# A change to a kernel

A Trainium2 kernel in raw Bass. Each change is traced through the code before it is run; then its result is given, and at the end why.

## The inputs

From the reference program:

~~~python
D_MODEL = 1024
BATCH = 1
SEQ = 512
DEPTH = 2
DN_HEADS = 4
DN_DK = 128
DN_DV = 128
DN_CONV = 4
DN_CHUNK = 64
DN_WIDTH = DN_HEADS * DN_DV
POOL_WINDOWS = (2, 4, 8, 16)
POOL_GROUP = 128
POOL_WIDTH = POOL_GROUP * len(POOL_WINDOWS)
SA_HEADS = 4
SA_HEAD_DIM = 128
SA_WIDTH = SA_HEADS * SA_HEAD_DIM
IDX_HEADS = 4
IDX_DIM = 64
TOPK_MAX = 256
Q_BLOCK = 128
ROPE_THETA = 10000.0
NORM_EPS = 1e-6
N_BRANCH = 3
BRANCH_WIDTH = 512
SPLIT_SIZES = (DN_WIDTH, DN_WIDTH, DN_WIDTH, DN_WIDTH, DN_HEADS, DN_HEADS,
               POOL_WIDTH, POOL_WIDTH,
               SA_WIDTH, SA_WIDTH, SA_WIDTH, SA_WIDTH, IDX_HEADS * IDX_DIM, IDX_DIM, IDX_HEADS,
               N_BRANCH * D_MODEL)
IN_WIDTH = sum(SPLIT_SIZES)
DEPTH_2 = 1
N_HEADS = 8
N_KV = 2
HEAD_DIM = 64
HPG = N_HEADS // N_KV
NSA_WIDTH = N_HEADS * HEAD_DIM
KV_WIDTH = N_KV * HEAD_DIM
ROPE_DIM = HEAD_DIM // 4
ROPE_THETA_2 = 500000.0
CMP_BLOCK = 32
CMP_STRIDE = 16
SLC_BLOCK = 64
N_SLC = 16
WINDOW = 512
def setup_inputs(seed=0):
    out = dict(first_inputs(seed))
    for name, value in second_inputs(seed + 1).items():
        if name != "x":
            out[name + "_2"] = value
    return out
def setup_inputs(seed=0):
    import zlib
    import numpy as np
    out = dict(_drawn_inputs(seed))
    spreads = {}
    factors = {'gate_b': 8.0,
     'dn_onorm': 5.524,
     'q_norm': 8.0,
     'k_norm': 8.0,
     'norm1_w_2': 8.0,
     'q_norm_w_2': 8.0,
     'k_norm_w_2': 21.816,
     'phi_k_pos_2': 64.0,
     'phi_v_pos_2': 194.68,
     'conv_b_2': 11.097,
     'lru_ba_2': 64.0,
     'lru_bx_2': 47.536,
     'norm2_w_2': 19.763}
    for name, (base, spread) in spreads.items():
        noise = np.random.default_rng([zlib.crc32(name.encode()), seed]).standard_normal(out[name].shape)
        drawn = base * np.exp(spread * noise) if base else spread * noise
        out[name] = jnp.asarray(drawn.astype(out[name].dtype))
    for name, factor in factors.items():
        out[name] = (out[name] * factor).astype(out[name].dtype)
    return out
~~~

## The kernel

This version passes the check below. Parts that the changes do not touch are left out, as marked.

~~~python
import math
from contextlib import ExitStack
import numpy as np
import concourse.bass as bass
from concourse import mybir
F32 = mybir.dt.float32
F32R = mybir.dt.float32r
ACT = mybir.ActivationFunctionType
ALU = mybir.AluOpType
AXX = mybir.AxisListType.X
T = 512
D = 1024
NK = 8
NEG = -1.0e30
MARK = -3.0e38
# ... lines 16 to 22 stand in the diff
RATES = (0.81, 0.764, 0.509, 0.8, 0.906)
def rows_and_gates():
    out = [("gate", 4)]
    for c in range(8):
        out += [("row", c), ("gate", 5 + 2 * c), ("gate", 6 + 2 * c)]
    return out + [("gate", j) for j in range(21, 24)]
def plan():
    out = []
    for l in range(2):
        out += [("gq", l, j) for j in range(4)]
# ... lines 33 to 36 left out
        out += [gate[i] if kind == "gate" else ("p", l, 3080 + 128 * i) for kind, i in rows_and_gates()]
# ... lines 38 to 64 left out
def pack_units(I):
# ... lines 66 to 72 left out
    for n, key in enumerate(keys):
        kind = key[0]
# ... lines 75 to 89 left out
        elif kind in ("gq", "oq", "q2q", "o2q", "f1q"):
# ... lines 91 to 115 left out
        self.at, self.parts, self.n = {}, [], 0
# ... lines 117 to 119 left out
        self.at[name] = (self.n, self.n + a.shape[1])
# ... lines 121 to 172 left out
    at, n = {}, 0
# ... lines 174 to 181 left out
        at[name] = (n, n + k)
        n += k
    return at, n
def pack_columns(I):
    at, n = column_names()
# ... lines 187 to 207 left out
    swapped = np.concatenate([np.arange(8, 16), np.arange(8), np.arange(16, 64)])
# ... lines 209 to 219 left out
    def then_inc(self, sem, n=1):
        return self
NOTHING = Nothing()
SHARED = {
# ... lines 224 to 230 left out
    "act_rows": "sum_hi qk_hi q2_hi k2_hi pl_p qk_sq qk_r q2_sq q2_r k2_sq k2_r conv_0 conv2_0 conv_th zc_a pl_a ga_a gelu_a rec_a",
    "act_attend": "sel_r sp_e ns_e cm_e gs_a",
    "act_compress": "cg_a ck_sq ck_r",
# ... lines 234 to 240 stand in the diff
    "dve_sums": "acc acc2 f_sq",
}
SEM_OF = {step: name for name, steps in SHARED.items() for step in steps.split()}
class Counts:
    def __init__(self, nc, stack):
        self.nc, self.stack, self.counting = nc, stack, True
        self.sems, self.n, self.value, self.used = {}, {}, {}, set()
    def sem(self, step):
        name = SEM_OF.get(step, step)
        if name not in self.sems:
            assert self.counting, name
            self.sems[name] = self.stack.enter_context(self.nc.semaphore("s_" + name))
        return self.sems[name]
    def turn(self, name, *key):
        self.sem(name)
        if self.counting:
            self.n[name] = self.n.get(name, 0) + 1
            assert (name, key) not in self.value, (name, key)
            self.value[(name, key)] = self.n[name]
    def sig(self, name, *key, by=1):
        s = self.sem(name)
        if not name.startswith("free"):
            of = SEM_OF.get(name, name)
            self.n[of] = self.n.get(of, 0) + by
            if self.counting:
                assert (name, key) not in self.value, (name, key)
                self.value[(name, key)] = self.n[of]
        if self.counting:
            assert (name, key) not in self.used, (name, key)
            self.used.add((name, key))
        assert (name, key) in self.value, (name, key)
        return s, by
    def dma(self, name, *key):
        return self.sig(name, *key, by=16)
    def at(self, name, *key):
        return (None, 0) if self.counting else (self.sem(name), self.value[(name, key)])
# ... lines 277 to 284 left out
    def wait_ge(self, sem, value):
        if self.e is not None and self.passed.get(sem.name, 0) < value:
            self.passed[sem.name] = value
            self.e.wait_ge(sem, value)
    def dma(self, out, in_):
        return NOTHING if self.e is None else self.e.dma_start(out, in_)
class Vec(Lane):
    def tt(self, out, a, b, op):
        return NOTHING if self.e is None else self.e.tensor_tensor(out, a, b, op)
# ... lines 294 to 300 left out
        return NOTHING if self.e is None else self.e.scalar_tensor_tensor(out=out, in0=a, scalar=s, in1=b, op0=op0, op1=op1)
# ... lines 302 to 339 left out
    def mm(self, out, lhsT, rhs, start, stop, share=False):
        return NOTHING if self.e is None else self.e.matmul(out, lhsT, rhs, start=start, stop=stop, skip_group_check=share)
# ... lines 342 to 347 left out
    for _ in main:
# ... lines 349 to 379 left out
def idle(n):
    for _ in range(n):
        yield
# ... lines 383 to 389 left out
def build(nc, units, consts, tabA, tabB, cols, poolw, lruw, phi1, phi2, x_in, x_out, cpack, apack, bpack):
# ... lines 391 to 394 left out
    names, _ = column_names()
    ctx = ExitStack()
    bk = Counts(nc, ctx)
    sig, dma, at, nth = bk.sig, bk.dma, bk.at, bk.nth
# ... lines 399 to 402 left out
    banks = [ctx.enter_context(nc.psum_tensor(f"bank{i}", [128, 512], F32)) for i in range(8)]
# ... lines 404 to 406 left out
    col = sb("col", [128, cols.shape[1]])
    colx = sb("colx", [128, 96])
    hh, hl = sb("hh", [128, 8, T], F32R), sb("hl", [128, 8, T], F32R)
# ... lines 410 to 412 left out
    tmp = [sb(f"tmp{i}", [128, T]) for i in range(4)]
    NS, AHEAD = 3, 3
    stage = [sb(f"st{i}", [128, U]) for i in range(NS)]
    wh = [sb(f"wh{i}", [128, U], F32R) for i in range(NS)]
    wl = [sb(f"wl{i}", [128, U], F32R) for i in range(NS)]
# ... lines 418 to 426 left out
    qk_d = nc.dram_tensor("qk", [128, 8, T], F32).ap()
# ... lines 428 to 432 left out
    xts = {"in": sb("xt_in", [128, 8, T], stack=xstack)}
    layer = []
    for l in range(2):
        L = Tiles()
# ... lines 437 to 439 left out
        L.yA = sb(f"yA{l}", [128, 4, T], stack=lay)
        L.bias3 = sb(f"bias{l}", [128, 256 + 384 + 512], stack=lay)
        L.wi = sb(f"wi{l}", [128, 4, 4], stack=lay)
        L.qi, L.ki = sb(f"qi{l}", [128, 2, T], stack=dn), sb(f"ki{l}", [128, T], stack=dn)
        L.rw = sb(f"rw{l}", [128, T], stack=dn)
        L.tpc = sb(f"tpc{l}", [128, 2, 4, 4], stack=dn)
        L.gcol = sb(f"gcol{l}", [128, 2, 4, 4], stack=dn)
        L.egl = sb(f"egl{l}", [128, 4, 4], stack=dn)
        L.qf, L.kf, L.vf = [sb(f"{n}f{l}", [128, 4, T], stack=dn) for n in "qkv"]
        L.hb2 = sb(f"hb{l}", [128, 24], stack=dn)
        L.aT = sb(f"aT{l}", [128, 4, 4, 128], stack=dtmp)
        L.lT = sb(f"lT{l}", [128, 4, 4, 128], stack=dtmp)
        L.kd = L.lT
        L.ik, L.iks = [L.lT[:, c, :, :].rearrange("p a b -> p (a b)") for c in range(2)]
        L.X0 = sb(f"X0{l}", [128, 4, 4, 128], stack=dtmp)
        L.vn, L.Sx = L.X0[:, 0, :, :], [L.X0[:, 1 + i, :, :] for i in range(2)]
        L.XT0 = sb(f"XT0{l}", [128, 4, 4, 128], stack=dtmp)
        L.Y = [sb(f"Y{e}{l}", [128, T], stack=dtmp) for e in range(2)]
        L.ER = sb(f"ER{l}", [128, 4, T], stack=dtmp)
        L.E, L.R = [L.ER[:, e, :] for e in range(2)], [L.ER[:, 2 + e, :] for e in range(2)]
        kv = sb(f"kv{l}", [128, 4, T], stack=dtmp)
        L.kb, L.vb = [kv[:, e, :] for e in range(2)], [kv[:, 2 + e, :] for e in range(2)]
        L.M, L.inv = kv[:, 0:2, :].rearrange("p a (j i) -> p (a j) i", i=32), kv[:, 2:4, :]
        L.X, L.XT = L.inv[:, 0, :].rearrange("p (i c) -> p i c", c=16), L.inv[:, 1, :].rearrange("p (c i) -> p c i", i=32)
        L.aa4 = L.E + L.R
        L.aa4k = [L.aT[:, c, :, :].rearrange("p a b -> p (a b)") for c in range(4)]
        L.m8s = sb(f"m8s{l}", [128, 8], stack=dtmp)
        L.scs = sb(f"scs{l}", [128, T], stack=dtmp)
        L.cdiag = sb(f"cdiag{l}", [128, 128], stack=dtmp)
        L.sqh, L.sql = [sb(f"{n}{l}", [128, T], F32R, stack=dtmp) for n in ("sqh", "sql")]
# ... lines 470 to 473 left out
        L.rwr = sb(f"rwr{l}", [128, T], F32R, stack=dr)
        sb(f"dr_small{l}", [128, 80], stack=dr)
        sb(f"dr_q{l}", [128, 4, T], stack=dr)
        L.kfr, L.vfr = [sb(f"{n}fr{l}", [128, 4, T], F32R, stack=dr) for n in "kv"]
        dr.close()
        lr = ExitStack()
        L.Lxr = [sb(f"Lxr{l}{i}", [128, T], F32R, stack=lr) for i in range(3)]
        lr.close()
        L.Lx = [sb(f"Lx{l}{i}", [128, T], stack=p3) for i in range(3)]
        L.qs, L.ks = [sb(f"{n}{l}", [128, 4, T], stack=p3) for n in ("qs", "ks")]
        sb(f"gapa{l}", [128, 80], stack=p3)
        L.acc = sb(f"acc{l}", [128, 8, T], stack=p3)
        L.cdg = sb(f"cdg{l}", [128, 128], stack=p3)
        L.pw = sb(f"pw{l}", [128, 4, 128], stack=p3)
        L.m8 = sb(f"m8{l}", [128, 16], stack=p3)
        L.st2 = sb(f"stat{l}", [128, 8], stack=p3)
        L.gt = [sb(f"gt{l}0", [128, T], stack=p3)]
        sb(f"gapy{l}", [128, 104], stack=p3)
        L.yh, L.yl = [sb(f"{n}{l}", [128, 4, T], F32R, stack=p3) for n in ("yh", "yl")]
        L.vs, L.zc = [sb(f"{n}{l}", [128, 4, T], stack=p3) for n in ("vs", "zc")]
        L.Px = sb(f"Px{l}", [128, 5 * 384], stack=p3)
# ... lines 495 to 497 left out
        L.mh, L.ml = [sb(f"{n}{l}", [128, 8, T], F32R, stack=p4) for n in ("mh", "ml")]
# ... lines 499 to 501 left out
        xts[l] = sb(f"xt{l}", [128, 8, T], stack=xstack)
    xstack.close()
    b2, comp, m3 = ExitStack(), ExitStack(), ExitStack()
    q2 = sb("q2", [128, 4, T], stack=b2)
    k2 = sb("k2", [128, 2, T], stack=b2)
# ... lines 507 to 514 left out
    oh, ol = [sb(n, [128, 8, T], F32R, stack=ov) for n in ("oh", "ol")]
# ... lines 516 to 562 left out
    def K(name, i=0, rows=slice(0, 128)):
        return col[rows, names[name][0] + i:names[name][0] + i + 1]
# ... lines 565 to 570 left out
    sq4 = lambda i: slice(128 * i, 128 * i + 128)
    R0, R1, R2, R3 = slice(0, 4), slice(32, 36), slice(64, 68), slice(96, 100)
    Q4 = [slice(32 * q, 32 * q + 32) for q in range(4)]
    order = [8 * n + m for n in (1, 0, 2) for m in range(8)]
    bias_at = (0, 0, 256, 640)
    norm_of = {"in": "norm0", 0: "norm1", "A": "nrmA", "B": "nrmB"}
    feeds = {"in": "n0", 0: "n1", "A": "nA", "B": "nB"}
    blocks4 = [(h, b) for h in range(4) for b in range(4)]
    heads2 = [(b, j, c, 2 if b < 2 else 1) for b in range(4) for j in range(2) for c in range(0, 4, 2 if b < 2 else 1)]
    ends2 = {n: (b, j) for n, (b, j, c, w) in enumerate(heads2) if c + w == 4}
    sC5 = sC.rearrange("p (g b c n) -> p g b c n", g=2, b=4, c=4)
# ... lines 582 to 588 stand in the diff
        return done(*key, k // 2) if k % 2 else at("pass", *key, k)
    def norm_sum(w):
        return banks[5] if w == "in" else nacc
    def row_tiles(c):
        return tmp[c % 2], pad[c % 2][:, 16:16 + T], (nacc, nr)[c % 2]
    def conv_tiles(c):
        return tmp[2 - 2 * (c % 2)], tmp[3 - 2 * (c % 2)]
# ... lines 596 to 599 left out
    tile_of = {what: i for i, what in enumerate(rows_and_gates())}
    def gate_bank(j):
        return tile_of["gate", j] % 2 if j >= 4 else j
    def row_bank(c):
        return tile_of["row", c] % 2
    def gate_key(l, j):
        return "p", l, 5452 + 1024 * (1, 0, 2)[j // 8] + 128 * (j % 8)
    def low(g, k):
        return at("hl_pool", g, k) if g[0] == "n" and k % 4 == 3 else at("hl", g, k)
    def merged(l, n, m):
        return at(f"free{m % 4}", "br", l, n, m) if n == 1 else at("acc", l, n, m)
    def tensor_program(e):
        pe = Ten(e)
        used, held = [0], [()] * 8
        def take(*key):
            n = used[0]
            assert keys[n] == key, (keys[n], key)
            used[0] += 1
            pe.wait_ge(*at("lo", n))
            return n
# ... lines 620 to 632 left out
        def tile(key, b, free, g):
            n = take(*key)
            o = bank(b, *free)
            for k in range(8):
                pe.wait_ge(*low(g, k))
                t = prod3(o, n, sq4(k), hh[:, k, :], hl[:, k, :], k == 0, k == 7)
                if k == 3:
                    yield
            t.then_inc(*sig("unit", n))
        def quad(key, frees, ready, xh, xl, after_k=None, then=None):
            start = 0
            if key == ("gq", 0):
                n, start = used[0], 1
                used[0] += 1
# ... lines 647 to 649 left out
                pe.wait_ge(*at("xh", "in", 0))
                for b in range(4):
                    pe.mm(banks[b][:], wh[n % NS][:, sq4(b)], xh[:, 0, :], True, False)
                pe.wait_ge(*ready(0))
                for b in range(4):
                    pe.mm(banks[b][:], wh[n % NS][:, sq4(b)], xl[:, 0, :], False, False)
                pe.wait_ge(*at("lo_first"))
# ... lines 657 to 666 stand in the diff
                        bank(b, *frees[b])
                    w = slice(512 * (k % 2) + 128 * b, 512 * (k % 2) + 128 * b + 128)
                    t = prod3(banks[b][:], n, w, xh[:, k, :], xl[:, k, :], k == 0, k == 7)
                    if k == 7 and b < 3:
                        t.then_inc(*sig("quad", *key, b))
                t.then_inc(*(sig("unit", n) if k % 2 else sig("pass", *key, k)))
                if k == after_k:
                    then()
        def norm(w, frees):
            def total():
# ... lines 677 to 680 left out
                else:
                    pe.wait_ge(*at("sum_lo", w))
                    summed(bank(7, "norm", w), onesr[:], tmpr[0][:], tmpr[1][:]).then_inc(*sig("norm_mm", w))
            quad(quads[w], frees, lambda k: at("xl", w, k), *raw[w], turn_of[w], total)
# ... lines 685 to 694 left out
        def proj(l):
            g = f"n{l}"
            def row(c):
                yield
                yield
                pe.wait_ge(*at("qk_lo", l, c))
                summed(bank(3, "qk_mean", l, c), meanr[:], layer[l].sqh[:], layer[l].sql[:]).then_inc(*sig("qk_mean", l, c))
# ... lines 702 to 1044 left out
        def nsa():
# ... lines 1046 to 1064 left out
            def turned(n):
                b, j, c, w = u[n]
                for g in range(2):
                    o = bank(5 + g, "ns_p", n, g)
                    pe.wait_ge(*at("ns_n", n, g))
                    for i in range(b + 1):
                        for k in range(w):
                            x = 128 * (b + 1) * k + 128 * i
                            t = pe.tr(o[:, sq4(w * i + k)], Ln2r[2 * (n % 2) + g][:, x:x + 128], identr[:])
                    t.then_inc(*sig("ns_t", n, g))
# ... lines 1075 to 1109 left out
        def merge3():
            for mp in range(4):
                n = take("nup", mp)
                for j in range(2):
# ... lines 1114 to 1118 left out
                    t.then_inc(*(sig("nup", m) if j == 0 else sig("unit", n)))
        def ffn():
            for half in range(2):
# ... lines 1122 to 1124 left out
                for m in range(8):
                    o = bank(m % 4, "f2", half, m)
                    for jj in range(2):
# ... lines 1128 to 1131 left out
                        t.then_inc(*sig("unit", n))
# ... lines 1133 to 1145 left out
        for _ in proj2():
# ... lines 1147 to 1153 left out
    def scalar_program(e):
        ac = Act(e)
        used, split = [0], [0]
        def ahead(n):
            while split[0] < min(n, n_units):
                u = split[0]
                split[0] += 1
                ac.wait_ge(*at(f"st{u % NS}", u))
                if u >= NS:
                    ac.wait_ge(*at("unit", u - NS))
                ac.cp(wh[u % NS][:], stage[u % NS][:]).then_inc(*sig("hi", u))
        def take(*key):
            n = used[0]
            assert keys[n] == key, (keys[n], key)
            used[0] += 1
            ahead(n + AHEAD)
        def tile(key):
            take(*key)
            yield
# ... lines 1173 to 1176 left out
        def raw_high(w, k):
            ac.act(raw[w][0][:, k, :], xts[w][:, k, :], ACT.Identity, K(norm_of[w], k), 0.0).then_inc(*sig("xh", w, k))
        def square(w, k):
            x = xts[w][:, k, :]
            if k == 0:
                ac.act(norm_sum(w)[:], x, ACT.Square, D ** -0.5).then_inc(*sig("sq", w, 0))
            else:
                if k > 4:
                    ac.wait_ge(*at("nacc", w, k - 4))
                ac.act(tmp[k % 4][:], x, ACT.Square, D ** -0.5).then_inc(*sig("sq", w, k))
        def norm(w):
            key, g = quads[w], feeds[w]
            rooted, split_k = False, 0
            if w != "in":
                ac.wait_ge(*at("nacc", w, 7))
                ac.cp(tmpr[0][:], nacc[:]).then_inc(*sig("sum_hi", w))
            for j in range(5):
                if j < 4:
# ... lines 1195 to 1201 stand in the diff
                    ac.act(banks[7][:], nr[:], ACT.Exp, -0.5).then_inc(*sig("nrb", w))
                    ac.act(nr[:], nr[:], ACT.Exp, -0.5).then_inc(*sig("nr", w))
                    rooted = True
                while rooted and split_k < 2 * j:
# ... lines 1206 to 1208 left out
                    ac.cp(hh[:, k, :], tmp[k % 4][:]).then_inc(*sig("hh", g, k))
                    split_k += 1
            ahead(used[0] + AHEAD)
        def halve(g, out, acc, m):
            ac.act(out[:, m, :], acc[:, m, :], ACT.Copy, 0.5).then_inc(*sig("hh", g, m))
        def gate(l, j):
            n, m, g, b = (1, 0, 2)[j // 8], j % 8, gate_at(j), gate_bank(j)
            bias = layer[l].hb2[:, 8 * n + m:8 * n + m + 1]
            if j < 4:
                ac.wait_ge(*at(f"free{j}", "gate", l, j))
                ac.act(tmp[g][:], tmp[g][:], ACT.Tanh, 0.5, bias).then_inc(*sig("gate0", l, j))
            else:
                ac.act(tmp[g][:], banks[b][:], ACT.Tanh, 0.5, bias).then_inc(*sig(f"free{b}", "gate", l, j))
        def front1(l):
            L = layer[l]
# ... lines 1224 to 1227 left out
            for c in range(12):
# ... lines 1229 to 1234 left out
                else:
                    ac.wait_ge(*at("conv_v", l, c - 2, 4))
# ... lines 1237 to 1245 left out
                if c >= 4:
                    f, h = c // 4 - 1, c % 4
                    ac.wait_ge(*at("conv_v", l, c - 4, 4))
                    ac.act((L.aa4, L.aa4k)[f][h][:], (L.qf, L.kf)[f][:, h, :], ACT.Square, 0.5).then_inc(*sig("dn_sq", l, f, h))
        def proj(l):
            def index_q(c):
                x = row_tiles(c)[0]
                if c == 0:
                    ac.wait_ge(*at("conv_v", l, 11, 4))
# ... lines 1255 to 1257 left out
            def row(c):
                b, (x, _, x2) = row_bank(c), row_tiles(c)
                ac.wait_ge(*done("p", l, 3080 + 128 * c))
                if c < 2:
                    ac.wait_ge(*at("qi", l, c))
                else:
                    ac.wait_ge(*at(f"spill{c % 2}", "qk", l, c - 2))
                ac.cp(x[:], banks[b][:]).then_inc(*sig(f"free{b}", "qk", l, c))
                ac.wait_ge(*at(f"free{b}", "qk", l, c))
                ac.act(x2[:], x[:], ACT.Square).then_inc(*sig("qk_sq", l, c))
                if c > 0:
                    ac.wait_ge(*at("qk_mean", l, c - 1))
                ac.act(layer[l].sqh[:], x[:], ACT.Square).then_inc(*sig("qk_hi", l, c))
                yield
                yield
                ac.wait_ge(*at("qk_mean", l, c))
                rnorm(x2[:], banks[3][:], 3, ("qk_mean", l, c), "qk_r", l, c)
                yield
            def gate_of(j):
                ac.wait_ge(*done(*gate_key(l, j)))
                ac.wait_ge(*(at("conv_v", l, 11, 4) if j < 6 else at(f"spill{gate_at(j)}", "gate", l, j - 2)))
# ... lines 1279 to 1627 left out
        def nsa():
# ... lines 1629 to 1633 left out
            for n in range(len(u) + 3):
# ... lines 1635 to 1642 left out
                if 2 <= n <= len(u) + 1:
                    b, j, c, w = u[n - 2]
                    if n == 2:
                        ac.wait_ge(*at("ol", 7))
# ... lines 1647 to 1674 left out
        def squares_high(half, j):
            ac.wait_ge(*at("f_sq", half, j))
            ac.wait_ge(*(done("f2", 1, 7) if half == 1 else done("f1q", 3)))
            ac.cp(fh[:, j, :], tmp[j % 4][:]).then_inc(*sig("fh", half, j))
        def ffn():
            for half in range(2):
                for j in range(16):
                    r = tmp[j % 4]
# ... lines 1683 to 1695 left out
                        ac.dma(x_out[:, m, :], xt2[:, m, :]).then_inc(*dma("out", m))
            ac.wait_ge(*nth("out", 16 * 8))
        ac.tables()
# ... lines 1699 to 1718 stand in the diff
            weave(proj(l), (delta(l), RATES[0]), (select(l), RATES[1]))
            weave(front3(l), (sparse(l), RATES[2]))
            ac.wait_ge(*done("br", l, 0, 3))
            ac.wait_ge(*at("free7", "C", l, 3))
            pair(l, 2, 3, layer[l].zc[:, 3, :])
            for _ in merge(l, 2):
                pass
            out(("o", l), l)
        lam = col[:, names["lam"][0]:names["lam"][1]]
# ... lines 1728 to 1732 left out
        norm("A")
        for _ in proj2():
# ... lines 1735 to 1738 left out
        out(("o2",), "B")
        norm("B")
        ffn()
    def vector_program(e):
        dv = Vec(e)
        def low_half(out, src, high, feed, k):
            dv.wait_ge(*at("hh", feed, k))
            dv.tt(out, src, high.bitcast(F32), ALU.subtract).then_inc(*sig("hl", feed, k))
        def square(w, k):
            if k > 0:
# ... lines 1749 to 1752 left out
                dv.tt(nacc[:] if k == 7 else a[:], a[:], tmp[k % 4][:], ALU.add).then_inc(*sig("nacc", w, k))
        def raw_low(w, k):
            dv.wait_ge(*at("xh", w, k))
            dv.stt(raw[w][1][:, k, :], xts[w][:, k, :], K(norm_of[w], k), raw[w][0][:, k, :].bitcast(F32), ALU.mult, ALU.subtract).then_inc(*sig("xl", w, k))
        def norm(w):
            x, g = xts[w], feeds[w]
            if w != "in":
                dv.wait_ge(*at("sum_hi", w))
                dv.tt(tmpr[1][:], nacc[:], tmpr[0][:].bitcast(F32), ALU.subtract).then_inc(*sig("sum_lo", w))
            dv.wait_ge(*at("nrb", w))
            for k in range(9):
                if k < 8:
                    if k >= 4:
                        dv.wait_ge(*at("hh", g, k - 4))
                        dv.wait_ge(*low(g, k - 4))
                    dv.stt(tmp[k % 4][:], x[:, k, :], K(norm_of[w], k), banks[7][:], ALU.mult, ALU.mult).then_inc(*sig("hb", w, k))
# ... lines 1769 to 1771 left out
        def halve(g, low, high, acc, m):
            dv.wait_ge(*at("hh", g, m))
            dv.stt(low[:, m, :], acc[:, m, :], 0.5, high[:, m, :].bitcast(F32), ALU.mult, ALU.subtract).then_inc(*sig("hl", g, m))
        def rope(out, src, rotated, s1, cos, sin, free, name, *key):
            dv.tt(s1, rotated, sin, ALU.mult).then_inc(*sig(*free))
            dv.tt(out, src, cos, ALU.mult).then_inc(*sig("rope", name, *key))
            dv.wait_ge(*at(*free))
            dv.wait_ge(*at("rope", name, *key))
            dv.tt(out, out, s1, ALU.add).then_inc(*sig(name, *key))
        def index(out, x, xs, swapped, name, *key):
            dv.wait_ge(*swapped)
            dv.tt(out, x[:], TA("cosI"), ALU.mult).then_inc(*sig("rope", name, *key, 0))
            dv.tt(xs, xs, TA("sinI"), ALU.mult).then_inc(*sig("rope", name, *key, 1))
            dv.wait_ge(*at("rope", name, *key, 1))
            dv.tt(out, out, xs, ALU.add).then_inc(*sig(name, *key))
        def front1(l):
            L = layer[l]
            a, b = names[f"gateb{l}"]
            dv.ts(L.hb2[:], col[:, a:b], 0.5, ALU.mult).then_inc(*sig("hb2", l))
            for j in range(4):
                dv.wait_ge(*low(f"n{l}", 7 - j))
                dv.wait_ge(*quad_done(j, "gq", l))
                dv.tt(tmp[3 - j][:], banks[j][:], nr[:], ALU.mult).then_inc(*sig(f"free{j}", "gate", l, j))
            dv.set(L.rw[:], 0.0).then_inc(*sig("rw0", l))
            def small(c):
# ... lines 1797 to 1803 left out
                if c == 5:
                    dv.wait_ge(*at("tab", "A"))
                    index(L.ki[:], L.ik, L.iks, at("swapik", l, 4), "ki", l)
            for c in range(12):
# ... lines 1808 to 1810 left out
                for i in range(1, 4):
                    if i > 1:
                        dv.wait_ge(*at("conv_v", l, c, i - 1))
                    t = dv.stt(cv[:, i:T], banks[b][:, 0:T - i], K(f"conv{l}", 4 * c + 3 - i), cv[:, i:T], ALU.mult, ALU.add)
                    t.then_inc(*(sig("conv_v", l, c, i) if i < 3 else sig(f"free{b}", "conv", l, c)))
                small(c)
                dv.wait_ge(*at("conv_th", l, c))
                dv.stt((L.qf, L.kf, L.vf)[c // 4][:, c % 4, :], th[:], 1.0, cv[:], ALU.add, ALU.mult).then_inc(*sig("conv_v", l, c, 4))
        def proj(l):
            L = layer[l]
# ... lines 1821 to 1823 left out
            dv.wait_ge(*at("tab", "A"))
            def index_q(c):
                x, xs, _ = row_tiles(c)
                yield
                yield
                index(L.qi[:, c, :], x, xs, at(f"swap{c}", "iq", l, 96), "qi", l, c)
            def row(c):
# ... lines 1831 to 1839 stand in the diff
                yield
                dv.wait_ge(*at("qk_n", l, c, 1))
                dv.tt(x[:], x[:], xs, ALU.add).then_inc(*sig("qk_n", l, c, 2))
                dv.wait_ge(*at("qk_n", l, c, 2))
                dv.wait_ge(*at("qk_r", l, c))
                dv.tt(x[:], x[:], x2[:], ALU.mult).then_inc(*sig("qk_o", l, c))
            def jobs():
                for c in range(2):
                    yield idle(1), index_q(c)
                for kind, i in rows_and_gates():
                    yield idle(1), row(i) if kind == "row" else idle(1)
            yield from lagged(jobs())
        def delta(l):
            L, aa4 = layer[l], layer[l].aa4
# ... lines 1854 to 1883 left out
            dv.tt(L.gcol[:, 1, :, :], f4(banks[5][:, 0:16]), gc, ALU.subtract).then_inc(*sig("free5", "gl", l))
# ... lines 1885 to 2076 left out
        def split(l, n, c, src):
            L = layer[l]
            dv.wait_ge(*at("yh", l, n, c))
            dv.tt(L.yl[:, c, :], src, L.yh[:, c, :].bitcast(F32), ALU.subtract).then_inc(*sig("yl", l, n, c))
# ... lines 2081 to 2124 left out
        def out(key, l):
            w = "A" if l == 1 else l
            for m in range(8):
                x = xts[w][:, m, :]
                dv.wait_ge(*(quad_done(m, key[0] + "q", *key[1:]) if m < 4 else done(*key, m)))
                dv.wait_ge(*at("x_in", l))
# ... lines 2131 to 2137 left out
            dv.stt(x, x, wcol, a, ALU.mult, ALU.mult).then_inc(*sig(name, *key))
        def proj2():
            dv.wait_ge(*at("tab", "B"))
# ... lines 2141 to 2150 stand in the diff
                yield
                dv.wait_ge(*at(*name, 1))
                dv.tt(out, out, x, ALU.add).then_inc(*sig(*name, 2))
                dv.wait_ge(*at(*name, 2))
                dv.wait_ge(*root)
                dv.tt(out, out, a, ALU.mult).then_inc(*sig(*last))
# ... lines 2157 to 2167 stand in the diff
            yield from lagged(jobs())
            for j in range(3):
                if j < 2:
# ... lines 2171 to 2176 left out
        def windows(j):
            a, b = names[("posk", "posv")[j]]
            pos = col[:, a:b]
# ... lines 2180 to 2207 left out
        def lru():
            def recurrence(c):
                xc, g2, b = xcs[c % 2], tmp[(2 * c + 1) % 4], gelu_bank(c)
                dv.wait_ge(*at("gelu_a", c, 2))
                if c > 0:
                    dv.wait_ge(*at("rec_v", c - 1, 5))
                dv.stt(gy[:], g2[:], 1.0, banks[b][:], ALU.add, ALU.mult).then_inc(*sig(f"free{b}", "g1", c))
                dv.wait_ge(*at("free3", "ii", c))
                dv.stt(ii[:], ii[:], 1.0, xc[:], ALU.add, ALU.mult).then_inc(*sig("rec_v", c, 0))
                yield
                dv.wait_ge(*at("rec_a", c, 2))
                dv.stt(rr[:], xc[:], 1.0, rr[:], ALU.add, ALU.mult).then_inc(*sig("rec_v", c, 1))
                dv.wait_ge(*at("rec_v", c, 1))
                dv.ts(rr[:], rr[:], 1e-18, ALU.max).then_inc(*sig("rec_v", c, 2))
                yield
                dv.wait_ge(*at("rec_a", c, 4))
                dv.stt(ii[:], ii[:], 0.5, rr[:], ALU.mult, ALU.mult).then_inc(*sig("rec_v", c, 3))
                dv.wait_ge(*at("rec_v", c, 3))
                dv.scan(xc[:], aa[:], ii[:], 0.0).then_inc(*sig("rec_v", c, 4))
                dv.wait_ge(*at("rec_v", c, 4))
                dv.stt(xc[:], xc[:], 0.5, gy[:], ALU.mult, ALU.mult).then_inc(*sig("rec_v", c, 5))
                yield
            prev = iter(())
            for c in range(8):
# ... lines 2232 to 2235 left out
                for i in range(1, 4):
                    if i > 1:
                        dv.wait_ge(*at("conv2", c, i - 1))
                    t = dv.stt(xc[:, i:T], banks[0][:, 0:T - i], K("conv2", 4 * c + 3 - i), xc[:, i:T], ALU.mult, ALU.add)
                    t.then_inc(*(sig("conv2", c, i) if i < 3 else sig("free0", "xc", c)))
# ... lines 2241 to 2244 left out
                dv.stt(g2[:], g2[:], 1.0 / 0.044715, banks[b][:], ALU.add, ALU.mult).then_inc(*sig("gelu", c, 2))
# ... lines 2246 to 2262 left out
        def nsa():
# ... lines 2264 to 2316 left out
            for c in range(4):
                dv.wait_ge(*at("yh2", c))
                dv.tt(yl2[:, c, :], onT[:, c, :], yh2[:, c, :].bitcast(F32), ALU.subtract).then_inc(*sig("yl2", c))
# ... lines 2320 to 2332 left out
        def squares_low(half, j):
            dv.wait_ge(*at("fh", half, j))
            dv.tt(fl[:, j, :], tmp[j % 4][:], fh[:, j, :].bitcast(F32), ALU.subtract).then_inc(*sig("fl", half, j))
        def ffn():
            for half in range(2):
                for j in range(16):
                    r = tmp[j % 4]
                    if half == 0 and j < 4:
                        dv.wait_ge(*low("nB", 4 + j))
# ... lines 2342 to 2357 left out
        dv.ts(onesr[:], zero[:, 0:128], 1.0, ALU.add)
        dv.ts(meanr[:], zero[:, 0:128], 1.0 / 128.0, ALU.add)
        for g, r in enumerate(G2):
# ... lines 2361 to 2373 stand in the diff
            L = layer[l]
            norm(("in", 0)[l])
            front1(l)
            weave(proj(l), (delta(l), RATES[0]), (select(l), RATES[1]))
            weave(front3(l), (sparse(l), RATES[2]))
            split(l, 2, 3, layer[l].zc[:, 3, :])
            for _ in merge(l, 2):
                pass
            out(("o", l), l)
        lam = col[:, names["lam"][0]:names["lam"][1]]
        ba, bx = [col[:, names[n][0]:names[n][1]] for n in ("ba", "bx")]
# ... lines 2385 to 2397 left out
        dv.wait_ge(*at("hb", "A", 7))
        for a in (q2, k2):
# ... lines 2400 to 2402 left out
        for _ in proj2():
# ... lines 2404 to 2407 left out
        out(("o2",), "B")
        norm("B")
        ffn()
    def pool_program(e):
        gp = Vec(e)
        used, split = [0], [0]
        def ahead(n):
            while split[0] < min(n, n_units):
                u = split[0]
                split[0] += 1
# ... lines 2418 to 2423 stand in the diff
                used[0] += 1
                ahead(used[0] - 1 + AHEAD)
        def tile():
            take()
# ... lines 2428 to 2441 stand in the diff
            for a in (L.X0, L.XT0):
                gp.wait_ge(*at("quad", "gq", l, 0))
                gp.set(a[:], 0.0).then_inc(*sig("x_zero", l, a is L.XT0))
            yield from idle(8)
            for n in range(5):
                if n > 0:
                    h = n - 1
                    gp.wait_ge(*at("h_eg", l, h))
                    gp.wait_ge(*at("h_kk", l, h))
                    gp.tt(L.qf[:, h, :], L.qf[:, h, :], L.Y[h % 2][:], ALU.mult).then_inc(*sig("h_qg", l, h))
                yield
        def lru():
            def parts(c):
                xc = xcs[c % 2]
                gp.wait_ge(*at("rec_v", c, 5))
                gp.cp(oh[:, c, :], xc[:]).then_inc(*sig("oh", c))
                gp.wait_ge(*at("oh", c))
                gp.tt(ol[:, c, :], xc[:], oh[:, c, :].bitcast(F32), ALU.subtract).then_inc(*sig("ol", c))
            for c in range(8):
# ... lines 2461 to 2463 left out
                if c == 1:
                    gp.wait_ge(*at("kz0"))
                    gp.set(vcz[:], 0.0).then_inc(*sig("vcz0"))
                    gp.set(sC, 0.0).then_inc(*sig("sC0"))
# ... lines 2468 to 2472 left out
        gp.wait_ge(*at("hi_first"))
        gp.tt(wl[0][:, 0:half], stage[0][:, 0:half], wh[0][:, 0:half].bitcast(F32), ALU.subtract).then_inc(*sig("lo_first"))
        gp.wait_ge(*at("hi", 0))
        gp.tt(wl[0][:, half:U], stage[0][:, half:U], wh[0][:, half:U].bitcast(F32), ALU.subtract).then_inc(*sig("lo", 0))
        split[0] = 1
# ... lines 2478 to 2490 stand in the diff
        take(60)
    def sync_program(e):
        sp = Lane(e)
        used, loaded = [0], [0]
        def feed(n):
            while loaded[0] < min(n, n_units):
                u = loaded[0]
                loaded[0] += 1
                if u >= NS:
                    sp.wait_ge(*at("lo", u - NS))
                sp.dma(stage[u % NS][:], units[u]).then_inc(*dma(f"st{u % NS}", u))
        def take(count=1):
            for _ in range(count):
                used[0] += 1
                feed(used[0] - 1 + AHEAD + NS)
        def tile():
            take()
            yield
        def proj(l):
            def swap(out, x, n, name, *key):
# ... lines 2511 to 2513 left out
            def index_q(c):
                x, xs, _ = row_tiles(c)
# ... lines 2516 to 2518 left out
            def row(c):
                x, xs, _ = row_tiles(c)
                sp.wait_ge(*at(f"free{row_bank(c)}", "qk", l, c))
                swap(xs, x, 64, f"swap{c % 2}", "qk", l, c)
                yield from idle(7)
                sp.wait_ge(*at("qk_o", l, c))
                sp.dma(qk_d[:, c, :], row_tiles(c)[0][:]).then_inc(*dma(f"spill{c % 2}", "qk", l, c))
            def gate(j):
                sp.wait_ge(*at(f"free{gate_bank(j)}", "gate", l, j))
                sp.dma(gates_d[order[j]], tmp[gate_at(j)][:]).then_inc(*dma(f"spill{gate_at(j)}", "gate", l, j))
# ... lines 2529 to 2533 left out
                    yield tile(), row(i) if kind == "row" else gate(i)
# ... lines 2535 to 2565 left out
        def gates(l, i):
            if i < 24:
# ... lines 2568 to 2570 left out
                sp.dma(layer[l].gt[i % 3][:], gates_d[order[i]]).then_inc(*dma(f"gt{i % 3}", l, i))
# ... lines 2572 to 2578 left out
        def proj2():
            for c in range(4):
                sp.wait_ge(*at(f"free{c}", "q2", c))
# ... lines 2582 to 2588 left out
            def key(j):
                sp.wait_ge(*at(f"free{6 + j}", "k2", j))
# ... lines 2591 to 2616 left out
        def lru():
# ... lines 2618 to 2624 left out
                    sp.wait_ge(*at("lru_mm", c))
                    sp.dma(lw[c % 2][:], lruw[:, :, c + 2, :]).then_inc(*dma(f"lw{c % 2}", c + 2))
                yield
            take()
# ... lines 2629 to 2642 stand in the diff
            take(4)
            take()
            for j in range(4):
                sp.wait_ge(*at("gate0", l, j))
                sp.dma(gates_d[order[j]], tmp[3 - j][:]).then_inc(*dma(f"spill{3 - j}", "gate", l, j))
            sp.dma(L.cdiag[:], cd_d[:, 384:512]).then_inc(*dma("cdiag", l))
            take(2)
            if l == 0:
                sp.dma(tabs[:, 0:apack.n], tabA).then_inc(*dma("tab", "A"))
# ... lines 2652 to 2661 left out
            for g in range(2):
                sp.wait_ge(*at(f"spill{g}", "qk", l, 6 + g))
# ... lines 2664 to 2671 left out
            for n in range(3):
                for mp in range(4):
# ... lines 2674 to 2676 left out
                    if (n, mp) == (2, 0):
# ... lines 2678 to 2680 left out
                        sp.dma(xts[l][:], (x_in, scratch)[l]).then_inc(*dma("x_in", l))
            take(8)
            sp.wait_ge(*at("free7", "x", l, 7))
            sp.dma(scratch, xts[l][:]).then_inc(*dma("kept_x", l))
        sp.dma(tabs[:, 0:bpack.n], tabB).then_inc(*dma("tab", "B"))
        take(4)
        sp.wait_ge(*at("kz0"))
        for _ in proj2():
# ... lines 2689 to 2693 left out
        sp.dma(xt2[:], scratch).then_inc(*dma("x_in", "B"))
# ... lines 2695 to 2701 left out
    with nc.Block() as block:
        @block.sync
        def _(e):
            sync_program(e)
        @block.tensor
        def _(e):
            tensor_program(e)
        @block.vector
        def _(e):
            vector_program(e)
        @block.scalar
        def _(e):
            scalar_program(e)
        @block.gpsimd
        def _(e):
# ... lines 2717 to 2742 left out
~~~

## The check

Each version is built for the chip and then run in the instruction-level simulator with its race detector on. The run must end, and the outputs must be finite and agree with the reference within bounds. A version can fail by a data race, a semaphore race, a deadlock, NaN or inf, wrong values, a read of memory that it has not written, or a refusal by the build. The simulator fills memory that was never written with NaN and refuses most reads of bytes that still belong to an earlier tile.

## Change 1, to the kernel above

~~~diff
--- before.py
+++ after.py
@@ -16,7 +16,7 @@
 EPS = 1e-6
 U = 1024
 INVERSE, BACK = 21, 11
-WARM = 4
+WARM = 3
 CUTS = (4, 8, 11, 14, 17, 21, 25)
 SELECT = (8, 12, 3)
 KEPT = (0, 1, 2, 3, 6, 7)
@@ -234,7 +234,7 @@
     "pool_zero": "vcz0 sC0",
     "dve_small": "exact colx identr rw0 hb2 small_v hn gcol lam kz0 gs",
     "dve_heads": "h_e h_n h_k vn0 sc_e inv",
-    "dve_rows": "sum_lo qk_lo q2_lo k2_lo qi ki qk_n qk_o q2_n q2r k2_n k2r rope conv_v conv2 gelu rec_v",
+    "dve_rows": "sum_lo qi ki qk_n qk_o q2_n q2r k2_n k2r rope conv_v conv2 gelu rec_v",
     "dve_attend": "top sel sp_r sp_n ns_r ns_n cm_v cm_n",
     "dve_pool": "pl_v pl_m pl_u pl_z yAg",
     "dve_compress": "cz cg ck_n kcr",
@@ -582,7 +582,7 @@
     sC3 = sC.rearrange("p (h n) -> p h n", n=32)[:, :, 0:31]
     G2 = [slice(0, 64), slice(64, 128)]
     quads = {"in": ("gq", 0), 0: ("gq", 1), "A": ("q2q",), "B": ("f1q",)}
-    turn_of = {"in": 5, 0: 1, "A": 1, "B": 1}
+    turn_of = {"in": 4, 0: 1, "A": 1, "B": 1}
     def quad_done(b, *key):
         return done(*key, 3) if b == 3 else at("quad", *key, b)
     def pass_done(k, *key):
@@ -657,10 +657,29 @@
                 for b in range(4):
                     t = pe.mm(banks[b][:], wl[n % NS][:, sq4(b)], xh[:, 0, :], False, False)
                 t.then_inc(*sig("pass", *key, 0))
-                pe.wait_ge(*at("lo", n))
             for k in range(start, 8):
-                if k % 2 == 0:
+                if key == ("gq", 0) and k == 2:
+                    n = used[0]
+                    used[0] += 1
+                    pe.wait_ge(*at("lo_half"))
+                elif k % 2 == 0:
                     n = take(*key, k // 2)
+                if key == ("gq", 0) and k == 3:
+                    pe.wait_ge(*at("lo", n))
+                if key == ("gq", 0) and k == 1:
+                    w = [slice(512 + 128 * b, 640 + 128 * b) for b in range(4)]
+                    pe.wait_ge(*at("hi", n))
+                    pe.wait_ge(*at("xh", "in", 1))
+                    for b in range(4):
+                        pe.mm(banks[b][:], wh[n % NS][:, w[b]], xh[:, 1, :], False, False)
+                    pe.wait_ge(*ready(1))
+                    for b in range(4):
+                        pe.mm(banks[b][:], wh[n % NS][:, w[b]], xl[:, 1, :], False, False)
+                    pe.wait_ge(*at("lo", n))
+                    for b in range(4):
+                        t = pe.mm(banks[b][:], wl[n % NS][:, w[b]], xh[:, 1, :], False, False)
+                    t.then_inc(*sig("unit", n))
+                    continue
                 pe.wait_ge(*ready(k))
                 for b in range(4):
                     if k == 0:
@@ -1195,7 +1214,7 @@
                     take(*key, j)
                 else:
                     ahead(used[0] + AHEAD - 1)
-                if not rooted and 2 * j > turn_of[w]:
+                if not rooted and 2 * j >= turn_of[w]:
                     ac.wait_ge(*at("norm_mm", w))
                     ac.act(nr[:], banks[7][:], ACT.Ln, 1.0, eps).then_inc(*sig("free7", "norm", w))
                     ac.wait_ge(*at("free7", "norm", w))
@@ -1699,20 +1718,21 @@
         half = U // 2
         ac.wait_ge(*at("first0"))
         ac.cp(wh[0][:, 0:half], stage[0][:, 0:half]).then_inc(*sig("hi_first"))
-        ac.wait_ge(*at("col"))
+        ac.wait_ge(*at("norm_col"))
         for k in range(8):
-            ac.wait_ge(*at(f"x{k}", "in"))
+            ac.wait_ge(*at(f"x{k - k % 2 if k > 1 else k}", "in"))
             raw_high("in", k)
             if k == 0:
                 ac.wait_ge(*at("first1"))
                 ac.cp(wh[0][:, half:U], stage[0][:, half:U]).then_inc(*sig("hi", 0))
                 split[0] = 1
+            if k in (1, 3):
+                ahead(2 + k // 3)
             if k > 0:
                 square("in", k - 1)
-            if k in (1, 4):
-                ahead(2 + k // 4)
         square("in", 7)
         ac.wait_ge(*at("consts"))
+        ac.wait_ge(*at("col"))
         for l in range(2):
             norm(("in", 0)[l])
             front1(l)
@@ -1831,9 +1851,8 @@
                 x, xs, x2 = row_tiles(c)
                 w = "q" if c < 4 else "k"
                 yield
+                dv.wait_ge(*at(f"swap{c % 2}", "qk", l, c, 64))
                 dv.wait_ge(*at("qk_hi", l, c))
-                dv.tt(L.sql[:], x2[:], L.sqh[:].bitcast(F32), ALU.subtract).then_inc(*sig("qk_lo", l, c))
-                dv.wait_ge(*at(f"swap{c % 2}", "qk", l, c, 64))
                 dv.stt(x[:], x[:], K(f"{w}n{l}"), TA("cosA"), ALU.mult, ALU.mult).then_inc(*sig("qk_n", l, c, 0))
                 dv.stt(xs, xs, K(f"{w}swap{l}"), TA("sinA"), ALU.mult, ALU.mult).then_inc(*sig("qk_n", l, c, 1))
                 yield
@@ -2141,10 +2160,9 @@
             for c in range(4):
                 dv.wait_ge(*quad_done(c, "q2q"))
                 dv.tt(lt[c][:], banks[c][:], nr[:], ALU.mult).then_inc(*sig(f"free{c}", "q2", c))
-            def turned(out, x, w, ws, cos, sin, a, name, swapped, squared, root, last, low, high, lo):
+            def turned(out, x, w, ws, cos, sin, a, name, swapped, squared, root, last):
+                dv.wait_ge(*swapped)
                 dv.wait_ge(*squared)
-                dv.tt(low, a, high.bitcast(F32), ALU.subtract).then_inc(*sig(*lo))
-                dv.wait_ge(*swapped)
                 dv.stt(x, x, w, cos, ALU.mult, ALU.mult).then_inc(*sig(*name, 0))
                 dv.stt(out, out, ws, sin, ALU.mult, ALU.mult).then_inc(*sig(*name, 1))
                 yield
@@ -2157,11 +2175,11 @@
             def query(c):
                 yield
                 yield from turned(q2[:, c, :], lt[c][:], K("qn2"), K("qswap2"), TB("cos"), TB("sin"), tmp[c % 2][:],
-                                  ("q2_n", c), at("swapq", 72), at("q2_hi", c), at("q2_r", c), ("q2r", c), ol[:, c, :], oh[:, c, :], ("q2_lo", c))
+                                  ("q2_n", c), at("swapq", 72), at("q2_hi", c), at("q2_r", c), ("q2r", c))
             def key(j):
                 yield
                 yield from turned(k2[:, j, :], onT[:, j, :], K("kn2", 1 + j), K("kswap2", 1 + j), TB("cos"), TB("sin"), tmp[2 + j][:],
-                                  ("k2_n", j), at(f"swapk{j}", 72), at("k2_hi", j), at("k2_r", j), ("k2r", j), ol[:, 4 + j, :], oh[:, 4 + j, :], ("k2_lo", j))
+                                  ("k2_n", j), at(f"swapk{j}", 72), at("k2_hi", j), at("k2_r", j), ("k2r", j))
             def jobs():
                 for j in range(4):
                     yield idle(1), both(query(j), idle(1) if j < 2 else key(j - 2))
@@ -2361,13 +2379,14 @@
             for f, c in enumerate(G2):
                 t = dv.ts(blkr[r, c], zero[r, c], float(f == g), ALU.add)
         t.then_inc(*sig("exact"))
-        dv.wait_ge(*at("col"))
+        dv.wait_ge(*at("norm_col"))
         for k in range(8):
             raw_low("in", k)
             if k > 0:
                 square("in", k - 1)
         square("in", 7)
         dv.wait_ge(*at("consts"))
+        dv.wait_ge(*at("col"))
         dv.set(colx[:], 0.0).then_inc(*sig("colx"))
         dv.cp(identr[:], ident).then_inc(*sig("identr"))
         for l in range(2):
@@ -2418,6 +2437,8 @@
                 gp.wait_ge(*at("hi", u))
                 for c in (slice(0, U // 2), slice(U // 2, U)):
                     t = gp.tt(wl[u % NS][:, c], stage[u % NS][:, c], wh[u % NS][:, c].bitcast(F32), ALU.subtract)
+                    if u == 1 and c.start == 0:
+                        t.then_inc(*sig("lo_half"))
                 t.then_inc(*sig("lo", u))
         def take(count=1):
             for _ in range(count):
@@ -2428,14 +2449,16 @@
             yield
         def norm(w):
             g = feeds[w]
-            last = max(4, turn_of[w] + 1) // 2 + 1
-            for j in range(5):
-                if j < 4:
-                    take()
-                for k in (3, 7):
-                    if j == (last if k == 3 else 4):
-                        gp.wait_ge(*at("hh", g, k))
-                        gp.tt(hl[:, k, :], tmp[3][:], hh[:, k, :].bitcast(F32), ALU.subtract).then_inc(*sig("hl_pool", g, k))
+            def low_part(k):
+                gp.wait_ge(*at("hh", g, k))
+                gp.tt(hl[:, k, :], tmp[3][:], hh[:, k, :].bitcast(F32), ALU.subtract).then_inc(*sig("hl_pool", g, k))
+            for j in range(4):
+                if j == 3 and w == "in":
+                    low_part(3)
+                take()
+                if j == 3 and w != "in":
+                    low_part(3)
+            low_part(7)
             ahead(used[0] + AHEAD)
         def delta(l):
             L = layer[l]
@@ -2478,13 +2501,29 @@
         for l in range(2):
             norm(("in", 0)[l])
             take(13)
+            def row(c):
+                x2 = row_tiles(c)[2]
+                yield
+                gp.wait_ge(*at("qk_hi", l, c))
+                gp.tt(layer[l].sql[:], x2[:], layer[l].sqh[:].bitcast(F32), ALU.subtract).then_inc(*sig("qk_lo", l, c))
+                yield
             def jobs():
-                for _ in range(30):
+                for c in range(2):
                     yield tile(), idle(1)
+                for kind, i in rows_and_gates():
+                    yield tile(), row(i) if kind == "row" else idle(1)
             weave(lagged(jobs()), (delta(l), RATES[0]))
             take(4 + 4 + 12 + 12 + 8)
         norm("A")
-        take(4 + 3)
+        def low_squares(c):
+            for name, n, i, a in (("q2", c, c, tmp[c % 2]), ("k2", c - 2, 2 + c, tmp[c])):
+                if n >= 0:
+                    gp.wait_ge(*at(f"{name}_hi", n))
+                    gp.tt(ol[:, i, :], a[:], oh[:, i, :].bitcast(F32), ALU.subtract).then_inc(*sig(f"{name}_lo", n))
+        for c in range(4):
+            take()
+            low_squares(c)
+        take(3)
         lru()
         take(13 + 8 + 4 + 8)
         norm("B")
@@ -2629,14 +2668,18 @@
             yield from idle(3)
         half = U // 2
         sp.dma(stage[0][:, 0:half], units[0][:, 0:half]).then_inc(*dma("first0"))
-        sp.dma(col[:], cols).then_inc(*dma("col"))
-        for k in range(8):
-            sp.dma(xts["in"][:, k, :], x_in[:, k, :]).then_inc(*dma(f"x{k}", "in"))
+        a, b = names["norm0"]
+        for k in (0, 1, 2, 4, 6):
+            c = slice(k, k + 1 if k < 2 else k + 2)
+            sp.dma(xts["in"][:, c, :], x_in[:, c, :]).then_inc(*dma(f"x{k}", "in"))
             if k == 0:
+                sp.dma(col[:, a:b], cols[:, a:b]).then_inc(*dma("norm_col"))
                 sp.dma(stage[0][:, half:U], units[0][:, half:U]).then_inc(*dma("first1"))
                 loaded[0] = 1
-            if k in (1, 3):
+            if k in (1, 2):
                 feed(loaded[0] + 1)
+        assert a == 0
+        sp.dma(col[:, b:], cols[:, b:]).then_inc(*dma("col"))
         sp.dma(cst[:], consts[:, 0:n_cst]).then_inc(*dma("consts"))
         for l in range(2):
             L = layer[l]
~~~

### Trace

1. Hunks in diff order.
- `WARM` goes from 4 to 3.
- `dve_rows` loses `qk_lo q2_lo k2_lo`, which become semaphores of their own.
- `turn_of["in"]` goes from 5 to 4.
- `quad` for `("gq", 0)`: k=1 written out by hand, k=2 waits `lo_half`, k=3 waits `lo`; banks 0 to 3.
- Scalar norm: `>` becomes `>=`.
- Scalar prologue: waits `norm_col`, paired x chunks, `ahead` moved before `square`, `col` waited later.
- Vector: the `sql` and `ol` subtractions leave `row` and `turned`; `col` wait split.
- Pool: `lo_half` increment, norm reordered, `row(c)` and `low_squares` added.
- Sync: x in five DMAs, `col` in two, feed at k=1 and 2.

2. Are the x chunks covered? The loop gives c = 0:1, 1:2, 2:4, 4:6, 6:8 on x0, x1, x2, x4, x6, each one DMA by 16. Scalar's `k - k % 2 if k > 1 else k` gives 0, 1, 2, 2, 4, 4, 6, 6. Every k is covered by a full count of a semaphore with one DMA. Vector reaches x through `xh`. This closes.

3. Is any part of `col` read before it lands? `raw_high` and `raw_low` read `K("norm0", k)`, k 0 to 7, columns a:b, behind `norm_col`. The rest, `col[:, b:]`, has `col` waited before `norm(...)` and `front1` on scalar, and before `colx` on vector. `assert a == 0` needs norm0 to be the first name; `column_names` is left out. A failure there would stop the build, and the assertion suggests a fact the writer checked.

4. Feeding of the first units. Sync: loaded=1, then feed(2) at k=1 loads unit 1 and feed(3) at k=2 loads unit 2. Scalar: `ahead(2)` at k=1 waits st1, `ahead(2 + 1)` at k=3 waits st2. No unit wait, since u < NS. Neither DMA waits on compute, so the earlier position of `ahead` cannot form a cycle.

5. Quad "in". k=0 opens banks 0 to 3 with start True. k=1 uses columns 512+128b to 640+128b of unit 0: `hi 0` covers the second half of `wh[0]`, `xh 1` and `ready(1)` the movers, `lo 0` the low half. All have start False, and the last increments `unit 0`, as the generic odd k would. `continue` skips only `after_k`, which is 4. k=2: n=1, used becomes 2; w = 0:512. Pool increments `lo_half` on the slice starting at 0 of u=1, after waiting `hi 1`, so `wh[1]` is also ordered. k=3 uses 512:1024 after `lo 1`. k=4 takes unit 2. Pool's concurrent write of the upper half of `wl[1]` is disjoint from k=2's read.

6. Can the earlier root deadlock? Scalar j=1: `ahead(4)`, hi 3 waits unit 0. j=2: `ahead(5)`, hi 4 waits unit 1 (PE k=3); 4 >= 4, so it waits `norm_mm`. PE issues that after k=4, needing only `lo 2`, from pool's first take, and xl 4; squares 0 to 7 were issued in scalar's prologue. Then splits 0 to 3. If the omitted lines wait `pass_done(k)`, k=3 is unit 1, already met. j=3: hi 5 waits unit 2, splits 4 and 5. j=4: 6 and 7.

7. Pool beside it. Takes at j=0, 1, 2 give lo 1,2, then 3, then 4, needing hi 4, which scalar issues before its root. Then `low_part(3)` waits hh 3, made at scalar j=2 with no new lo. Vector's hb 7 waits `low(g, 3)`, now produced before lo 5; scalar's split 7 waits hb 7. Take four waits hi 5, issued at scalar j=3 before any split needing hb 7. `low_part(7)` follows. No cycle. For turn 1 the conditions `2j > 1` and `2j >= 1` agree, and the old `last` was 3, so the other norms keep their order.

8. `sql` on pool. Operands are the `x2` tile (`nacc` or `nr`), `sqh` and `sql`, all SBUF, same form as the `wl` subtraction. Reads: pool waits `qk_hi c`, later on scalar than `qk_sq c`. Who overwrites? `rnorm` writes x2 after `qk_mean c`; PE issues that after `qk_lo c`. `sqh` for c+1 waits `qk_mean c`. Pool's next `sql` waits `qk_hi c+1`, itself behind `qk_mean c`. Vector still waits `qk_hi` and the swap before altering x in place. First write of the aliased `sql` bytes: scalar row 0 waits `qi`, hence all earlier vector work. Closed both ways.

9. Is the semaphore value sound with a new incrementing engine? `Counts` adds per shared name; a group split over two engines could be a semaphore race. The three names left `dve_rows`, so each has pool alone. Semaphore count: five new (three lows, `lo_half`, `norm_col`), minus x3, x5, x7, net +2; the total is not formable here.

10. Order of pool in the projection. Jobs: 2 + 28 = 30 tiles, as before. Pool's row acts on its second step, PE waits on its third, scalar needs the mean on its third. Pool's tile at slot s waits unit s-1, which PE has issued before that `qk_lo`. Pool's delta waits `h_eg` and `h_kk`. If PE makes one at slot s+1, it needs pool's main up to slot s, already issued before the side step. The slack shrinks from two slots to about one, and the producing lines and `lagged` are left out. This stays the one open ordering.

11. `low_squares`. c=0: ol[0] from tmp[0]; c=2: ol[2] from tmp[0] and k2 0 into ol[4] from tmp[2]; c=3: ol[3] from tmp[1], k2 1 into ol[5] from tmp[3]. These match the removed argument `ol[:, 4 + j]` and the kept `tmp[2 + j]`. Takes 4+3 match. Each take runs three units ahead, and the scalar high parts appear to be of the same slot, though those lines are omitted. The printed vector `turned` keeps both waits and merely swaps them. Pool's later `ol` writes in `lru` follow `rec_v`, behind vector's `q2_r` waits.

12. `WARM` has its use left out; one fewer warm-up trip touches no printed wait. Weighing: no race or missing writer found. The riskiest new access is pool's read of x2 with its write of `sql`, closed by PE's `at("qk_lo", l, c)` wait before `qk_mean`. The remaining doubt is a cycle between pool's delta waits and `qk_lo`. The forecast is a pass.

Verdict before the run: it passes the check (chance of passing: 82 in 100).

### Result

The version passed the check. It also gave the right result on a Trainium2 chip.

## Why change 1 passed

A near version failed with a data race:

~~~text
RaceCondition: Single-core race (core 0)
WRITE(tmp0) without proper synchronization with prior op READ(tmp0) which is Activation instruction #103, but this WRITE is only synchronized with Activation instructions through #102.
Prior Instruction I-14325 : ACT Activation out=[dt.float32r@sqh0_set:[[512, 128], [1, 512]]] in=[dt.float32@tmp0_set:[[512, 128], [1, 512]], 0, 1, 0] func=ActivationFunctionType.Square  update:S[s_act_rows]++1
[cut]
~~~

From that version to this one:

~~~diff
--- before.py
+++ after.py
@@ -1853,5 +1853,5 @@
                 yield
                 dv.wait_ge(*at(f"swap{c % 2}", "qk", l, c, 64))
-                dv.wait_ge(*at("qk_sq", l, c))
+                dv.wait_ge(*at("qk_hi", l, c))
                 dv.stt(x[:], x[:], K(f"{w}n{l}"), TA("cosA"), ALU.mult, ALU.mult).then_inc(*sig("qk_n", l, c, 0))
                 dv.stt(xs, xs, K(f"{w}swap{l}"), TA("sinA"), ALU.mult, ALU.mult).then_inc(*sig("qk_n", l, c, 1))
@@ -2176,9 +2176,9 @@
                 yield
                 yield from turned(q2[:, c, :], lt[c][:], K("qn2"), K("qswap2"), TB("cos"), TB("sin"), tmp[c % 2][:],
-                                  ("q2_n", c), at("swapq", 72), at("q2_sq", c), at("q2_r", c), ("q2r", c))
+                                  ("q2_n", c), at("swapq", 72), at("q2_hi", c), at("q2_r", c), ("q2r", c))
             def key(j):
                 yield
                 yield from turned(k2[:, j, :], onT[:, j, :], K("kn2", 1 + j), K("kswap2", 1 + j), TB("cos"), TB("sin"), tmp[2 + j][:],
-                                  ("k2_n", j), at(f"swapk{j}", 72), at("k2_sq", j), at("k2_r", j), ("k2r", j))
+                                  ("k2_n", j), at(f"swapk{j}", 72), at("k2_hi", j), at("k2_r", j), ("k2r", j))
             def jobs():
                 for j in range(4):
~~~

The easiest place to break was the wait guarding Vector's in-place write of `x`. Scalar reads `x` twice in `row`: for `x2`, signalled `qk_sq`, then for `sqh`, signalled `qk_hi`. Vector then overwrites it with `dv.stt(x[:], x[:], ...)`. In the kernel before the change Vector itself subtracted `L.sqh`, so its `dv.wait_ge(*at("qk_hi", l, c))` also covered the second read. The change moves that subtraction to Pool, so the wait looks removable, yet this version keeps it.

The near version waited `qk_sq`. Its message names a write of `tmp0` synchronized only through Activation #102, while #103, the Square into `sqh0_set`, still reads `tmp0`. Both signals count on `act_rows`, and `qk_sq` comes one increment before `qk_hi`. The message names only the `tmp0` read and write; that the writer is the `stt` is likely.

The `q2_hi` and `k2_hi` waits likely do the same in `turned`. That pair is not in the message, and the Scalar lines are left out.

The deciding rule, from the code and the message, is that an in-place write must be ordered behind every earlier read of the same bytes by another engine, here by the wait for `qk_hi`. The new consumer is ordered too: PE waits `qk_lo` before `qk_mean`, and Scalar waits `qk_mean` before `rnorm` rewrites `x2`. The chip run also gave the right result.

The trace in hindsight. Step 8 decided it with "Vector still waits `qk_hi` and the swap before altering x in place", which is exactly the protection the near version lacked; step 11 noted the same for `turned`. Step 12 nevertheless ranked Pool's read of `x2` as the riskiest access, and the near version broke on `x` instead. Step 3 (`column_names`), step 6 (what the splits wait for), step 10 (`lagged`, the makers of `h_eg` and `h_kk`) and step 11 (the Scalar high parts) rested on left-out lines. The pass settles that the build accepts `assert a == 0`, that the two extra semaphores fit, and that Pool's delta waits form no cycle with `qk_lo`.

To carry over. When a subtraction moves to another engine, check whether the wait in front of it also protected a later in-place write on the old engine, and keep that write behind the last read of the tile, not an earlier signal from the same reader.
